# A change to a kernel

A Trainium2 kernel in raw Bass. Each change is traced through the code before it is run; then its result is given, and at the end why.

## The inputs

From the reference program:

~~~python
D_MODEL = 1024
BATCH = 1
SEQ = 256
DEPTH = 1
CHUNK = 64
EPS = 1e-6
NEG_BIG = -1e30
HG_HEADS = 8
HG_DK = 128
HG_DV = 128
HG_QK = HG_HEADS * HG_DK
HG_W = HG_HEADS * HG_DV
ML_HEADS = 4
ML_DQK = 128
ML_DV = 256
ML_CONV = 4
ML_QK = ML_HEADS * ML_DQK
ML_W = ML_HEADS * ML_DV
MB_HEADS = 16
MB_P = 64
MB_GROUPS = 4
MB_N = 128
MB_CONV = 4
MB_W = MB_HEADS * MB_P
MB_CONV_DIM = MB_W + 2 * MB_GROUPS * MB_N
D_FF = 2816
FFN_CONV = 3
N_BRANCH = 3
IN_SPLITS = (HG_QK, HG_QK, HG_W, HG_W,
             2 * ML_QK, ML_W, 2 * ML_HEADS, ML_W,
             MB_W, MB_CONV_DIM, MB_HEADS,
             N_BRANCH * D_MODEL)
N_IN = sum(IN_SPLITS)
DEPTH_2 = 2
GRID_W = 64
CTX_LEN = 256
A_WIDTH = D_MODEL // 4
A_GROUPS = 4
A_GDIM = A_WIDTH // A_GROUPS
CHUNK_2 = 128
B_HEAD_DIM = 64
B_HEADS = (D_MODEL // 2) // B_HEAD_DIM
B_KV_HEADS = B_HEADS // 4
B_WIDTH = B_HEADS * B_HEAD_DIM
WINDOW = 128
BLOCK = 128
C_V_DIM = 64
C_QK_DIM = C_V_DIM // 2
C_HEADS = (D_MODEL // 4) // C_V_DIM
def setup_inputs(seed=0):
    out = dict(first_inputs(seed))
    for name, value in second_inputs(seed + 1).items():
        if name != "x":
            out[name + "_2"] = value
    return out
def setup_inputs(seed=0):
    import zlib
    import numpy as np
    out = dict(_drawn_inputs(seed))
    spreads = {}
    factors = {'hg_norm_g': 3.815,
     'ml_conv_b': 8.0,
     'ml_norm_g': 4.073,
     'mb_conv_b': 4.33,
     'ffn_conv_b': 4.489,
     'b_ada_2': 4.096,
     'norm1_g_2': 8.0,
     'norm2_g_2': 8.0,
     'a_bs_2': 8.0,
     'b_qnorm_2': 8.0,
     'b_knorm_2': 8.0,
     'b_sink_2': 8.0,
     'c_qnorm_2': 8.0,
     'c_knorm_2': 8.0,
     'c_lam_2': 8.0,
     'c_subln_2': 64.0,
     'conv_b_2': 8.0}
    for name, (base, spread) in spreads.items():
        noise = np.random.default_rng([zlib.crc32(name.encode()), seed]).standard_normal(out[name].shape)
        drawn = base * np.exp(spread * noise) if base else spread * noise
        out[name] = jnp.asarray(drawn.astype(out[name].dtype))
    for name, factor in factors.items():
        out[name] = (out[name] * factor).astype(out[name].dtype)
    return out
~~~

## The kernel

This version passes the check below. Parts that the changes do not touch are left out, as marked.

~~~python
from contextlib import ExitStack, contextmanager
import numpy as np
import concourse.bass as bass
from concourse import mybir
F32 = mybir.dt.float32
F32R = mybir.dt.float32r
U8 = mybir.dt.uint8
ALU = mybir.AluOpType
ACT = mybir.ActivationFunctionType
AX = mybir.AxisListType
P = 128
D = 1024
DT = D // P
# ... lines 14 to 53 left out
class Core:
# ... lines 55 to 72 left out
    def phase(self):
        yield self.block
# ... lines 75 to 101 left out
    def split_low(self, eng, g, by):
        c = self.place(g)
        if c is None or self.stream[c][1] != by:
            return
        for i, piece in enumerate(self.pieces(c)):
            eng.wait_ge(self.high_ready.handle, 2 * g + i + 1)
            eng.tensor_tensor(self.low[:, g % 2, piece], self.ring[:, c % RING, piece],
                              self.high[:, g % 2, piece].bitcast(F32), ALU.subtract).then_inc(*self.low_ready[self.stream[c][1]].one())
# ... lines 110 to 148 left out
    for _ in range(n):
# ... lines 150 to 156 left out
        self.core, self.cond, self.select, self.bias, self.result, self.sums = core, cond, select, bias, result, sums
# ... lines 158 to 160 left out
        core, slot = self.core, self.core.ring[:, c % RING, :].rearrange("p (k n) -> p k n", k=DT)
# ... lines 162 to 184 left out
        core, g = self.core, n // self.TOGETHER
# ... lines 186 to 203 left out
        self.core, self.bias, self.result = core, bias, result
# ... lines 205 to 207 left out
        core, slot = self.core, self.core.ring[:, c % RING, :].rearrange("p (j k) -> p j k", j=2)
# ... lines 209 to 228 left out
    def __init__(self, core, name, X, H, streams, ident, bank, idle=None, between=(0, 0, 0)):
        self.core, self.X, self.H, self.streams, self.ident, self.bank = core, X, H, streams, ident, bank
# ... lines 231 to 239 left out
        self.before = {id(x): x.total for x in [self.squared, self.summed, self.rooted, self.turned, self.spread_out, self.folded]
                       + self.valued + self.highed + self.lowed}
# ... lines 242 to 258 left out
        core = self.core
# ... lines 260 to 272 left out
        core = self.core
# ... lines 274 to 285 left out
        core = self.core
# ... lines 287 to 292 left out
        core, per = self.core, self.n // len(biases)
# ... lines 294 to 302 left out
        core = self.core
# ... lines 304 to 427 left out
class AttentionAhead(Hook):
    def __init__(self, core, i, adaM, pv, rows=None):
        self.core, self.i, self.adaM, self.pv, self.rows = core, i, adaM, pv, rows
# ... lines 431 to 437 left out
    def dve(self, dve, link, n):
        core, nc, pv, lamc, scratch = self.core, self.core.nc, self.pv, self.core.lam, self.core.lam[:, 4:]
# ... lines 440 to 445 left out
        if n == (1 if self.i == 0 else 6):
            gains = core.mod_gains
# ... lines 448 to 453 left out
            if self.i == 0:
                fcol = pv("final", DT).rearrange("p a b -> p (a b)")
                link(nc.vector.tensor_tensor(core.first_weight, fcol, fcol, ALU.mult))
                link(nc.vector.tensor_scalar(core.first_weight, core.first_weight, EPS, None, ALU.add))
                link(nc.vector.tensor_tensor(core.first_gain, fcol, gains[:, 0, :, 0], ALU.mult))
# ... lines 459 to 464 left out
    def __init__(self, core, out, X, written):
        self.core, self.out, self.X, self.written, self.stored = core, out, X, written, core.sig("output_stored")
    def sp(self, sp, t):
        sp.wait_ge(*self.written.at(t + 1))
        sp.dma_start(self.out[t * P:(t + 1) * P, :], self.X[:, t, 0:S]).then_inc(*self.stored.dma())
class BranchNorm:
    def __init__(self, core, b, src, gain, gate, roots, per_root, Y):
        self.core, self.b, self.src, self.gain, self.gate, self.roots, self.per, self.Y = core, b, src, gain, gate, roots, per_root, Y
        self.root0 = (0, 4, 6)[b]
        self.squared, self.summed, self.rooted, self.valued, self.high, self.low = (core.sig("branch_" + n) for n in (
            "squared", "summed", "rooted", "valued", "high_ready", "low_ready"))
    def square(self, act, p):
        flat = self.src[:, 2 * p:2 * p + 2, :]
        out = self.core.norm_sq[:, p, :].rearrange("p (a b) -> p a b", a=2)
        self.core.nc.scalar.activation(out, flat, ACT.Square).then_inc(*self.squared.one())
    def sums(self, pe, p, bank):
        nc, psum, sq = self.core.nc, self.core.psum, self.core.norm_sq
        pe.wait_ge(*self.squared.at(4 * self.b + p + 1))
        if self.per == 1:
            mm = nc.tensor.matmul(psum[:, bank, :], self.core.ones[:, :], sq[:, p, :], start=True, stop=True)
        else:
            for i in range(2):
                mm = nc.tensor.matmul(psum[:, bank, p % 2 * S:(p % 2 + 1) * S], self.core.ones[:, :], sq[:, p, i * S:(i + 1) * S],
                                      start=(i == 0), stop=(i == 1), skip_group_check=True)
        mm.then_inc(*self.summed.one())
    def root(self, act, r, bank):
        act.wait_ge(*self.summed.at(4 * self.b + (r + 1) * self.per))
        self.core.nc.scalar.activation(self.roots[r], self.core.psum[:, bank, :], ACT.Sqrt, scale=1.0 / (P * self.per),
                                       bias=self.core.eps[:, 0:1]).then_inc(*self.rooted.one())
    def reciprocal(self, dve, link, r):
        dve.wait_ge(*self.rooted.at(self.root0 + r + 1))
        link(self.core.nc.vector.reciprocal(self.roots[r], self.roots[r]))
    def value(self, dve, link, p):
        nc, r = self.core.nc, p // self.per
        for i in range(2):
            t = 2 * p + i
            o = i * S if self.per == 1 else p % 2 * S
            ins = nc.vector.scalar_tensor_tensor(self.src[:, t, :], self.src[:, t, :], self.gain(t), self.roots[r][:, o:o + S],
                                                 ALU.mult, ALU.mult)
        if self.gate is not None:
            link(ins)
            pair = self.src[:, 2 * p:2 * p + 2, :]
            ins = nc.vector.tensor_tensor(pair, pair, self.gate[:, 2 * p:2 * p + 2, :], ALU.mult)
        ins.then_inc(*self.valued.one())
    def part_high(self, act, p):
        act.wait_ge(*self.valued.at(4 * self.b + p + 1))
        self.core.nc.scalar.activation(self.Y[0][:, 2 * p:2 * p + 2, :], self.src[:, 2 * p:2 * p + 2, :], ACT.Copy)\
            .then_inc(*self.high.one())
    def part_low(self, dve, p):
        dve.wait_ge(*self.high.at(4 * self.b + p + 1))
        self.core.nc.vector.tensor_tensor(self.Y[1][:, 2 * p:2 * p + 2, :], self.src[:, 2 * p:2 * p + 2, :],
                                          self.Y[0][:, 2 * p:2 * p + 2, :].bitcast(F32), ALU.subtract).then_inc(*self.low.one())
def pack_columns(items):
    at, n = {}, 0
    for name, w in items:
        at[name] = (n, w)
        n += w
    return at, n
PARS = [("norm1", DT), ("hg_norm", 1), ("ml_w", 4 * DT), ("ml_b", DT), ("ml_norm", 2), ("mb_w", 4 * 16),
        ("mb_b", 16), ("mb_norm", DT), ("norm2", DT), ("ff_w", 3 * 44), ("ff_b", 44), ("final", DT), ("mb_d", DT),
        ("gate_i", 1), ("gate_f", 1), ("dt_bias", 1), ("a_log", 1), ("cond", 2 * DT)]
for _i in range(LAYERS):
    PARS += [(f"{n}{_i}", w) for n, w in (
        ("norm1_", DT), ("norm2_", DT), ("b_ada", N_ADA), ("cw", 132), ("cb", 44), ("a_bs", 4),
        ("gain_b", 128), ("gain_c", 64), ("subln", 64), ("sink", 8), ("lam", 128))]
PAR_AT, PAR_N = pack_columns(PARS)
CONS = [("ident", P), ("causal", P), ("window", 2 * BANK), ("cos_b", 2 * 64), ("sin_b", 2 * 64),
        ("cos_c", 2 * 32), ("sin_c", 2 * 32)]
CON_AT, CON_N = pack_columns(CONS)
SMALL = [L for L in LEVELS if L <= 16]
LEV_N = (len(SMALL) + 1) * 32
def build(nc, a, out):
    with ExitStack() as ctx:
        core = Core(nc, ctx)
        sb, sig = core.sbuf, core.sig
# ... lines 540 to 559 stand in the diff
            return par[:, o:o + n]
        def pv(name, a_):
            o, w = PAR_AT[name]
            return par[:, o:o + w].rearrange("p (a b) -> p a b", a=a_)
        def cn(name, i=0, n=None):
            o, w = CON_AT[name]
            return con[:, o + i:o + i + (w if n is None else n)]
        def view(o, a_, b_):
            assert o + a_ * b_ <= HYBRID, (o, a_, b_)
            return core.arena[:, o:o + a_ * b_].rearrange("p (a b) -> p a b", a=a_)
        ident = cn("ident")
        causal = cn("causal")
        stream, counts = core.stream, [0, 0]
        NM = N_ADA * P // UNIT
        def modulation_slot():
            layer = 0 if counts[0] < NM else 1
            stream.append(((a["w_ada_2"], a["w_ada_rows"])[layer][counts[layer]], None))
            counts[layer] += 1
        def add(name, idx, low, first, rides=()):
            for i, n in enumerate(idx):
                stream.append((a[name][n], low if i else first))
                if i in rides:
                    modulation_slot()
        w_in_at = {"q": 0, "f": 4, "v": 8, "g": 12, "ml_qk": 16, "ml_v": 20, "ml_o": 24, "z": 28, "xbc": 32,
                   "gate0": 40, "gate1": 44, "gate2": 48}
        for n, (name, u) in enumerate(PLACES):
            src = a["w_in"][w_in_at[name] + u] if name in w_in_at else a["w_" + name][u]
            stream.append((src, "pool" if name in LOW_BY_POOL and n != 1 else "dve"))
            if n in RIDES:
                modulation_slot()
# ... lines 590 to 596 stand in the diff
                for half in range(2):
                    add("w_up_2", range(up0 + FFH * half, up0 + FFH * (half + 1)), "dve", "pool", ROW_RIDES[f"up{half}"])
                    add("w_down_2", range(down0 + half, down0 + 2 * DT, 2), "dve", "dve", ROW_RIDES[f"down{half}"])
            else:
                add("w_up_2", range(up0, up0 + FFT), "dve", "pool")
                add("w_down_2", range(down0, down0 + 2 * DT), "dve", "dve")
        assert counts == [NM, NM]
        with nc.Block() as core.block:
            x_ready = [sig(f"stream_ready_{half}") for half in range(2)]
            par_ready, const_set = sig("parameters_ready"), sig("constants_set")
            @core.block.sync
            def _(sp):
                for half in range(2):
                    sp.dma_start(X[:, 4 * half:4 * half + 4, 0:S], a["x"].rearrange("(k p) t -> p k t", p=P)[:, 4 * half:4 * half + 4, :])\
                        .then_inc(*x_ready[half].dma())
                o_, w_ = CON_AT["ident"]
                sp.dma_start(con[:, o_:o_ + w_], a["con"][:, o_:o_ + w_]).then_inc(*sig("identity_ready").dma())
                core.load(sp, 0)
                sp.dma_start(par[:, :], a["par"]).then_inc(*par_ready.dma())
            @core.block.vector
            def _(dve):
                nc.vector.memset(core.ones[:, :], 1.0)
                spread = [(1 - 0.8 + 0.6 * float(np.exp(-0.3 * i))) ** -2 for i in range(LAYERS)]
                for c, factor in enumerate([1.0, EPS, 64.0, 32.0] + spread):
                    nc.vector.memset(core.eps[:, c:c + 1], EPS * factor)
                nc.vector.memset(cond[:, :, :], 0.0).then_inc(*const_set.one())
            @contextmanager
            def arena(name):
                with nc.sbuf_tensor(name, [P, HYBRID], F32) as core.arena:
                    yield
                core.arena = None
            mod = Modulation(core, cond, select[:, :], pv("b_ada0", N_ADA), adaM[0][:, :, :], mod_sums)
            rows = RowModulation(core, pv("b_ada1", N_ADA), adaM[1])
            norm2 = TokenNorm(core, "second", X, H, [Stream(0, lambda t: pr("norm2", t), None, core.norm_sq)], ident, 3, 7, (3, 3, 6))
            with arena("arena_hybrid"):
                hybrid_block(core, a, X, H, pr, pv, cn, con, view, ident, causal, small, mod, norm2)
            def norms_of(i):
                gains, rt = core.mod_gains, core.norm_rt[:, :].rearrange("p (a b) -> p a b", a=4)
                shift = lambda s_: lambda t: adaM[i][:, t, s_:s_ + 1]
                ctx = Stream(1, lambda t: gains[:, 0, t, 1:2], shift(1), core.norm_sq)
                if i == 0:
                    own = Stream(0, lambda t: core.first_gain[:, t:t + 1], shift(0), rt, core.first_weight)
                    return (TokenNorm(core, "stream", X, H, [own, Stream(0, None, None, rt, own=False)], ident, 6),
                            TokenNorm(core, "context", X, H, [ctx], ident, 7))
                return TokenNorm(core, "stream", X, H, [ctx, Stream(0, lambda t: gains[:, 0, t, 0:1], shift(0), rt)], ident, 6, 7, (4, 3, 7)), None
            written = sig("proj_bank_free")
            xnorm, cnorm = norms_of(0)
            feed_forward(core, "1", X, H, S, norm2, lambda k, t: pr("ff_w", k * 44 + t), lambda t: pr("ff_b", t), 2,
                         lambda i, ps: nc.vector.tensor_tensor(X[:, i, 0:S], ps[:, 0:S], X[:, i, 0:S], ALU.add),
                         (4, 5, 6, 0, 1, 2, 7, 3), {}, sig("unit_done"), (2, 3, 4, 5, 0, 1),
                         [[NormBehind(xnorm, written, {4 * p + 3: p for p in range(4)}), ContextAhead(cnorm, core.eps[:, 0:1]),
                           AttentionAhead(core, 0, adaM[0], pv)]])
            for i in range(LAYERS):
                last = i == LAYERS - 1
                T = S if last else 2 * S
                def residual(part):
                    def f(n_, ps, only=None):
                        for s_ in only or range(T // S):
                            ins = nc.vector.scalar_tensor_tensor(X[:, n_, s_ * S:(s_ + 1) * S], ps[:, s_ * S:(s_ + 1) * S],
                                                                 adaM[i][:, part * DT + n_, s_:s_ + 1], X[:, n_, s_ * S:(s_ + 1) * S],
                                                                 ALU.mult, ALU.add)
                        return ins
                    return f
                side = None if last else rows
                with arena(f"arena_attention{i}"):
                    joined = attention_layer(core, a, i, X, H, pr, pv, cn, view, ident, small, adaM[i], xnorm,
                                             [written.at(n) for n in (-3, -2)])
                with ExitStack() as held:
                    gains, rt = core.mod_gains, core.norm_rt[:, :].rearrange("p (a b) -> p a b", a=4)
                    streams = [Stream(s_, lambda t, s_=s_: gains[:, 1, t, s_:s_ + 1], lambda t, s_=s_: adaM[i][:, 3 * DT + t, s_:s_ + 1],
                                      (core.norm_sq, rt)[s_]) for s_ in range(T // S)]
                    if last:
                        norm2 = TokenNorm(core, "second", X, H, streams, ident, 6, 7, (3, 3, 7))
                    else:
                        norm2 = TwoNorms(TokenNorm(core, "second", X, H, streams[:1], ident, 6),
# ... lines 672 to 687 left out
            @core.block.sync
            def _(sp):
                sp.wait_ge(store.stored.handle, 16 * DT)
def hybrid_block(core, a, X, H, pr, pv, cn, con, view, ident, causal, small, mod, norm2):
# ... lines 692 to 1084 left out
    with core.phase() as block:
        @block.sync
        def _(sp):
            for c in range(1, RING):
                core.load(sp, c)
            sp.dma_start(con[:, P:], a["con"][:, P:]).then_inc(*con_ready.dma())
            sp.dma_start(lv_in, a["levels"]).then_inc(*mk_ready.dma())
            sp.dma_start(flat(wg), a["w_gates"]).then_inc(*wg_ready.dma())
            core.release(sp, UNITS, mod)
            for half in range(2):
                sp.wait_ge(x_ready[half].handle, 16)
            sp.wait_ge(par_ready.handle, 16)
            sp.wait_ge(*ml.low.at(8))
            sp.dma_start(X[:, :, S:2 * S], a["ctx"].rearrange("(k p) t -> p k t", p=P)).then_inc(*sig("context_ready").dma())
            sp.wait_ge(core.sig("constants_ready").handle, 16)
        @block.tensor
# ... lines 1101 to 1182 left out
        @block.scalar
# ... lines 1184 to 1312 left out
        @block.gpsimd
        def _(pool):
            core.split_low(pool, 0, "pool")
            for n in range(1, UNITS):
                core.split_low(pool, n, "pool")
        @block.vector
        def _(dve):
            link = linker(dve, sig("dve_chain"))
            def low(n):
                core.split_low(dve, n, "dve")
# ... lines 1323 to 1445 left out
    core.taken = UNITS
def out_projection(core, a, H, T, operand, order, banks, first_use, residual, norm, eps, side):
    nc, units = core.nc, 4
    acc, free = core.sig("proj_acc_ready"), core.sig("proj_bank_free")
    g0 = core.taken
# ... lines 1451 to 1459 left out
    with core.phase() as block:
        @block.sync
        def _(sp):
            if side:
                for handle, value in first_use[0]:
                    sp.wait_ge(handle, value)
                sp.dma_start(side.rows[:, :, :].rearrange("p a b -> p (a b)"), a["cond_rows"]).then_inc(*side.rows_in.dma())
            core.release(sp, g0 + units, side)
        @block.tensor
        def _(pe):
            for n in range(whole):
                w = core.parts(g0 + n, DT, UNIT)
                for j in range(2):
                    i = 2 * n + j
                    if i >= len(banks):
                        pe.wait_ge(*free.at(i - len(banks) + 1))
                    else:
                        for handle, value in first_use.get(banks[i], ()):
                            pe.wait_ge(handle, value)
                    for at, k in enumerate(order if i == 0 else range(DT)):
                        if j == 0:
                            core.wait_parts(pe, g0 + n, k, DT)
                        if i == 0:
                            operand(pe, k)
                        mm = product(nc, core.psum[:, banks[i % len(banks)], 0:T], [p[:, k, j * P:(j + 1) * P] for p in w],
                                     [p[:, k, 0:T] for p in H], at == 0, at == DT - 1)
                    mm.then_inc(*acc.one())
                if n >= 1 and not split:
                    norm.sums(pe, n - 1)
            if not split:
                norm.sums(pe, units - 1)
                norm.spread(pe)
            else:
                n, w = whole, core.parts(g0 + whole, DT, UNIT)
                for s_ in range(2):
                    for j in range(2):
                        i = 2 * n + 2 * s_ + j
                        pe.wait_ge(*free.at(i - len(banks) + 1))
                        for k in range(DT):
                            if s_ == 0 and j == 0:
                                core.wait_parts(pe, g0 + n, k, DT)
                            if s_ and j and k == DT // 2:
                                norm.first.spread(pe)
                            mm = product(nc, bank(i)[:, s_ * S:(s_ + 1) * S], [p[:, k, j * P:(j + 1) * P] for p in w],
                                         [p[:, k, s_ * S:(s_ + 1) * S] for p in H], k == 0, k == DT - 1)
                        mm.then_inc(*acc.one())
                        if s_ and j == 0:
                            norm.first.sums(pe, units - 1)
        @block.scalar
        def _(act):
            for n in range(units):
                if n >= 1:
                    act.wait_ge(*acc.at(2 * n))
                core.split_high(act, g0 + n + 1)
                if side and n == 0:
                    act.wait_ge(side.rows_in.handle, 16)
                    core.nc.scalar.activation(side.rows[:, :, :], side.rows[:, :, :], ACT.Silu).then_inc(*side.rows_ready.one())
                if n >= 1:
                    act.wait_ge(*free.at(2 * n))
                    for each in norms:
                        each.square(act, n - 1)
            norms[0].root_table(act)
            act.wait_ge(*free.at(2 * units))
            norms[0].square(act, units - 1)
            norms[0].root(act, eps)
        @block.gpsimd
        def _(pool):
            for n in range(units):
                core.split_low(pool, g0 + n + 1, "pool")
        @block.vector
        def _(dve):
            for n in range(units):
                for each in norms:
                    each.fold(dve, n - 1)
                if n in rides:
                    side.dot(dve, m0 + rides.index(n), core.place(g0 + n) + 1)
                core.split_low(dve, g0 + n + 1, "dve")
                for i in (2 * n, 2 * n + 1):
                    dve.wait_ge(*acc.at(i + 1))
                    residual(i, bank(i), (0,) if n == whole else None).then_inc(*free.one())
            if split:
                dve.wait_ge(*acc.at(2 * units + 1))
                residual(2 * units - 2, bank(2 * units), (1,)).then_inc(*free.one())
            norms[0].reciprocal(dve)
# ... lines 1544 to 1547 left out
def feed_forward(core, tag, X, H, T, norm, cw, cb, lead, residual, up_banks, first_use, done_before, down_banks, hooks, side=None, rest=None):
# ... lines 1549 to 1573 left out
def up(core, H, T, first, n_units, lead_tap, conv3, tmp, uh, ul, norm, banks, first_use, done_before, side=None, rides=(), rest=None):
# ... lines 1575 to 1581 left out
    g0 = core.taken
# ... lines 1583 to 1586 left out
    with core.phase() as block:
        @block.sync
        def _(sp):
            core.release(sp, g0 + n_units, side)
        @block.tensor
        def _(pe):
            for n in range(n_units):
                w = core.parts(g0 + n, DT, UNIT)
                together = norm is not None and n == 0
                if together and split:
                    for j in range(2):
                        for handle, value in first_use.get(banks[j], ()):
                            pe.wait_ge(handle, value)
                    for s_, each in enumerate((norm.first, norm.later)):
                        cols = slice(s_ * S, (s_ + 1) * S)
                        for k in range(DT):
                            if s_ == 0:
                                core.wait_parts(pe, g0, k, DT)
                            each.operand(pe, k)
                            for j in range(2):
                                mm = product(nc, bank(j)[:, cols], [p[:, k, j * P:(j + 1) * P] for p in w],
                                             [p[:, k, cols] for p in H], k == 0, k == DT - 1)
                                if s_ and k == DT - 1:
                                    mm.then_inc(*acc.one())
                            if s_ == 0 and k == 4:
                                norm.later.sums(pe, DT // 2 - 1)
                            if s_ == 0 and k == 6:
                                norm.later.spread(pe)
                    continue
                for a_ in range(2 * DT):
                    k, j = (a_ // 2, a_ % 2) if together else (a_ % DT, a_ // DT)
                    i = 2 * n + j
                    if k == 0 and i >= len(banks):
                        pe.wait_ge(*free.at(i - len(banks) + 1))
                    elif k == 0:
                        for handle, value in first_use.get(banks[i], ()):
                            pe.wait_ge(handle, value)
                    if j == 0:
                        core.wait_parts(pe, g0 + n, k, DT)
                        if together:
                            norm.operand(pe, k)
                    mm = product(nc, bank(i)[:, 0:T], [p[:, k, j * P:(j + 1) * P] for p in w],
                                 [p[:, k, 0:T] for p in H], k == 0, k == DT - 1)
                    if k == DT - 1:
                        mm.then_inc(*acc.one())
        @block.vector
        def _(dve):
            link = linker(dve, core.sig("dve_chain"))
            def multiply(n):
                dve.wait_ge(*sil.at(n + 1))
                g = tmp[:, 2 * (n % 2), :]
                link(nc.vector.tensor_tensor(g, g, tmp[:, 2 * (n % 2) + 1, :], ALU.mult))
                dve.sem_inc(*prod.one())
            def convolve(n, j):
                i = 2 * n + j
                dve.wait_ge(*tap.at(i + 1))
                conv3(link, first + n + FFT * j, tmp[:, 2 * (n % 2) + j, :], bank(i))
                dve.sem_inc(*free.one())
                if j == 0:
                    dve.sem_inc(*filt.one())
            if norm and split:
                norm.parts(dve, rest[0])
            elif norm:
                norm.parts(dve)
            for n in range(n_units + 1):
                if n:
                    convolve(n - 1, 1)
                if n < n_units:
                    core.split_low(dve, g0 + n + 1, "dve")
                if n:
                    multiply(n - 1)
                if n in rides:
                    side.dot(dve, m0 + rides.index(n), core.place(g0 + n) + 1)
                if n < n_units:
                    convolve(n, 0)
        @block.scalar
        def _(act):
            def first_tap(n, j):
                i = 2 * n + j
                w, b = lead_tap(first + n + FFT * j)
                act.wait_ge(*acc.at(i + 1))
                if n >= 2 and j == 0:
                    act.wait_ge(*lo.at(n - 1))
                elif j == 0 and lo.base:
                    act.wait_ge(*lo.at(0))
                nc.scalar.activation(tmp[:, 2 * (n % 2) + j, :], bank(i)[:, 0:T], ACT.Identity, bias=b, scale=w)\
                    .then_inc(*tap.one())
            def first_weights():
                act.wait_ge(*done_before.at(0))
                core.split_high(act, g0 + 1)
            if norm and split:
                norm.highs(act, rest[1].at(1), first_weights)
            else:
                first_weights()
                if norm:
                    norm.highs(act)
            for n in range(n_units + 1):
                if n:
                    first_tap(n - 1, 1)
                if 0 < n < n_units:
                    core.split_high(act, g0 + n + 1)
                if n:
                    g = tmp[:, 2 * ((n - 1) % 2), :]
                    act.wait_ge(*filt.at(n))
                    nc.scalar.activation(g, g, ACT.Silu).then_inc(*sil.one())
                if n < n_units:
                    first_tap(n, 0)
                if n:
                    act.wait_ge(*prod.at(n))
                    nc.scalar.activation(uh[:, n - 1, :], tmp[:, 2 * ((n - 1) % 2), :], ACT.Copy).then_inc(*hi.one())
        @block.gpsimd
        def _(pool):
            for n in range(n_units):
                pool.wait_ge(*hi.at(n + 1))
                nc.gpsimd.tensor_tensor(ul[:, n, :], tmp[:, 2 * (n % 2), :], uh[:, n, :].bitcast(F32), ALU.subtract)\
                    .then_inc(*lo.one())
def down(core, u, T, both, banks, first_use, residual, hooks, side, rides):
# ... lines 1704 to 1708 left out
    g0 = core.taken
# ... lines 1710 to 1716 left out
    with core.phase() as block:
        @block.sync
        def _(sp):
            for n in range(units):
                core.release(sp, g0 + n + 1, side)
                for hook in hooks if n % per == per - 1 else ():
                    hook.sp(sp, n // per)
        @block.tensor
        def _(pe):
            for n in range(units):
                t, h = n // per, n % per
                w = core.parts(g0 + n, FFH, P)
                if h == 0 and t >= len(banks):
                    pe.wait_ge(*free.at(t - len(banks) + 1))
                elif h == 0:
                    for handle, value in first_use.get(banks[t], ()):
                        pe.wait_ge(handle, value)
                for k in range(FFH):
                    core.wait_parts(pe, g0 + n, k, FFH)
                    if t == 0:
                        pe.wait_ge(*lo.at(FFH * h + k + 1 - kept))
                    mm = product(nc, bank(t)[:, 0:T], [p[:, k, :] for p in w], [p[:, FFH * h + k, 0:T] for p in u],
                                 h == 0 and k == 0, h == per - 1 and k == FFH - 1)
                mm.then_inc(*(acc if h == per - 1 else past).one())
                for hook in hooks:
                    hook.pe(pe, n)
            for hook in hooks:
                hook.pe(pe, units)
        @block.scalar
        def _(act):
            for n in range(units):
                t, h = n // per, n % per
                if n and h:
                    act.wait_ge(*past.at(t + 1))
                elif n:
                    act.wait_ge(*acc.at(t))
                core.split_high(act, g0 + n + 1)
                for hook in hooks:
                    hook.act(act, n)
            for hook in hooks:
                hook.act(act, units)
        @block.gpsimd
        def _(pool):
            for n in range(units):
                core.split_low(pool, g0 + n + 1, "pool")
        @block.vector
        def _(dve):
            link = linker(dve, core.sig("dve_chain"))
            for n in range(units):
                t, h = n // per, n % per
                if n == 0:
                    core.split_low(dve, g0 + 1, "dve")
                if n in rides:
                    side.dot(dve, m0 + rides.index(n), core.place(g0 + n) + 1)
                if n:
                    core.split_low(dve, g0 + n + 1, "dve")
                if h == per - 1:
                    dve.wait_ge(*acc.at(t + 1))
                    residual(t, bank(t)).then_inc(*free.one())
                for hook in hooks:
                    hook.dve(dve, link, n)
def attention_layer(core, a, i, X, H, pr, pv, cn, view, ident, small, adaM, norm, banks_read):
# ... lines 1779 to 1783 left out
    ORDER = (6, 5, 7, 4, 2, 3, 1, 0)
# ... lines 1785 to 1789 left out
    LAST = [max(s for s, (u, _) in enumerate(HU) if u == w) for w in ORDER]
    FIRST = [min(s for s, (u, _) in enumerate(HU) if u == w) for w in ORDER]
    slot_c, slot_b, slot_a = LAST[1], LAST[5], LAST[6]
    S0 = slot_c + 3
    g0 = core.taken
    core.taken += len(ORDER)
# ... lines 1796 to 1812 left out
        at += a_ * b_
        return v_
    zq, zk, zcq, zck, zau, zav = (take(NT, w) for w in (512, 128, 256, 256, 256, 256))
    TT = take(9, 512)
    bv1 = take(NT, 2 * 65).rearrange("p t (h c) -> p t h c", h=2)
    cv = take(NT, 4 * 64)
    ws_t = take(1, 512)[:, 0]
    OB, OC = take(8, 65), take(4, 64)
    ETx = take(4, 512)
    ET = ETx.rearrange("p (u g) k -> p u g k", u=2)
    cols = take(1, 512)[:, 0]
    used = 0
    def columns_of(*shape):
        nonlocal used
        n = int(np.prod(shape))
        v_ = cols[:, used:used + n]
        used += n
        return v_ if len(shape) == 1 else v_.rearrange("p (a b) -> p a b", a=shape[0])
    ssq, ssk, sscq, ssck, ssav = (columns_of(NT, w) for w in (8, 2, 8, 8, 4))
    nrq, nrcq = columns_of(NT, 8), columns_of(NT, 8)
    mx, nb = columns_of(2 * U), columns_of(2 * U)
    tot, subs = columns_of(NT, 8), columns_of(NT, 4)
    csum, crec, cmix = columns_of(NT, 8), columns_of(NT, 8), columns_of(NT, 4)
    nsink = columns_of(8)
    E = core.norm_rt[:, :].rearrange("p (u g k) -> p u g k", u=2, g=2)
    r2 = core.norm_sq[:, :, :].rearrange("p a b -> p (a b)")
    tmp, sq = r2[:, 0:1024], r2[:, 1024:2048].rearrange("p (a b) -> p a b", a=2)
    lamc = core.lam
    wsT = ws_t.rearrange("p (g q) -> p g q", g=4)
    done, act_read, reduced = sig("half_unit_done"), sig("half_unit_read"), sig("squares_reduced")
    ws_in = sig("spatial_weights_ready")
    root_b, root_c, root_a = sig("roots_b"), sig("roots_c"), sig("roots_a")
    prep_b, prep_c, prep_a = sig("prepared_b"), sig("prepared_c"), sig("prepared_a")
    tu, tu_act, tu_dve = sig("turned"), sig("turned_read_by_act"), sig("turned_read_by_dve")
    scr, mxr, exr, tb, tbc, ov, ovr = (sig(n) for n in (
        "at_scores_ready", "at_max_ready", "at_exp_ready", "at_turned", "at_turned_read", "at_out_ready", "at_out_read"))
    snk, snk_exp = sig("sinks_added"), sig("sinks_exp")
    su, su_read = sig("side_written"), sig("side_read")
    b_done, c_done, sub_s = sig("b_normed"), sig("c_joined"), sig("subln_steps")
    ones_r, final_done, mixed = sig("ones_ready"), sig("final_norm_done"), sig("maps_mixed")
    SQUARED = (4, 2, 3, 6, 5, 1)
    def squares_before(s):
        return sum(1 for u, _ in HU[:s] if u in SQUARED)
    def long(u):
        return units[u][1] < 2
    def two_turns(u):
        return units[u][0] == "B" and long(u)
    def turns_before(u):
        return sum(2 if two_turns(x) else 1 for x in range(u) if units[x])
    def keys(u):
        return (0, 512) if long(u) else (S, S)
    SIDE = [("mix", 0), ("mix", 1)] + [("cat", j) for j in (0, 1, 6, 7, 2, 3, 4, 5)]
    def side_at(st):
        return range(6, len(SIDE)) if st == TAIL[-1] else [st - TAIL[0] - 3] if 3 <= st - TAIL[0] < 9 else []
    def side_bank(n):
        return n % 2 if n < 8 else n - 4
    def rope(dve, link, zz, n, w, t, kind, m):
        f = w // 4
        cosv = cn("cos_" + kind, t * w, w).unsqueeze(1).broadcast_to([P, n, w])
        sinv = cn("sin_" + kind, t * w, w).rearrange("p (x e f) -> p x e f", x=2, e=2)
        m1 = m[:, 0:n * w].rearrange("p (n w) -> p n w", n=n)
        m2 = m[:, n * w:2 * n * w].rearrange("p (n w) -> p n w", n=n)
        z5, m5 = (v_.rearrange("p n (x e f) -> p n x e f", x=2, e=2) for v_ in (zz, m2))
        nc.vector.tensor_tensor(m1, zz, cosv, ALU.mult)
        for e in range(2):
            ins = nc.vector.tensor_tensor(m5[:, :, :, e, :], z5[:, :, :, 1 - e, :],
                                          sinv[:, :, e, :].unsqueeze(1).broadcast_to([P, n, 2, f]), ALU.mult)
        link(ins)
        link(nc.vector.tensor_tensor(zz, m1, m2, ALU.add))
    def zq_heads(t, g):
        return zq[:, t, :].rearrange("p (j g c) -> p g j c", j=4, g=2)[:, g]
    with core.phase() as block:
        @block.sync
        def _(sp):
            sp.wait_ge(*sig("proj_acc_ready").at(0))
            sp.dma_start(ws_t, a["a_ws"][i]).then_inc(*ws_in.dma())
            core.release(sp, g0 + len(ORDER))
            sp.wait_ge(*ws_in.at(16))
        @block.tensor
        def _(pe):
            def scores(u):
                kind, t, h = units[u]
                k0, nk = keys(u)
                bank = 2 + 2 * (u % 2)
                if u >= 2:
                    pe.wait_ge(*exr.at(rank(u - 1)))
                if u in (0, 1):
                    pe.wait_ge(*tu_act.at(2))
                    pe.wait_ge(*tu_dve.at(2))
                if u in (B0, B0 + 1):
                    pe.wait_ge(*tu_act.at(4))
                    pe.wait_ge(*tu_dve.at(4))
                if u == B0 + 3:
                    pe.wait_ge(*tu_act.at(5))
                for m in range(2):
                    if kind == "B":
                        r, n, jq, jk = 64 * m, 64, h, 4
                    else:
                        r, n, jq, jk = 64 * (h % 2) + 32 * m, 32, 5 + h // 2, 7 + h // 2
                    mm = nc.tensor.matmul(psum[:, bank + m, 0:nk], TT[r:r + n, jq, t * P:(t + 1) * P],
                                          TT[r:r + n, jk, k0:k0 + nk], start=True, stop=True, tile_position=(r, 0))
                mm.then_inc(*scr.one())
            def turn(u, second):
                kind, t, h = units[u]
                nk = keys(u)[1]
                if second and not two_turns(u):
                    return
                use = turns_before(u) + second
                if kind == "C":
                    pe.wait_ge(*mixed.at(rank(u + 1)))
                elif not second:
                    pe.wait_ge(*exr.at(rank(u + 1)))
                if use:
                    pe.wait_ge(*tbc.at(use))
                if u == B0:
                    pe.wait_ge(*tu_act.at(5))
                for m in (0,) if kind == "C" else (second,) if long(u) else (0, 1):
                    for kt in range(nk // P):
                        c = kt * P if long(u) else m * S + kt * P
                        mm = nc.tensor.transpose(psum[:, 6, c:c + P], E[:, u % 2, m, kt * P:(kt + 1) * P], ident)
                mm.then_inc(*tb.one())
            def values(u):
                kind, t, h = units[u]
                k0, nk = keys(u)
                pe.wait_ge(*tbc.at(turns_before(u + 1)))
                if rank(u):
                    pe.wait_ge(*ovr.at(rank(u)))
                if u == B0:
                    pe.wait_ge(*ones_r.at(1))
                for m in range(2 if kind == "B" else 1):
                    for kt in range(nk // P):
                        if kind == "B":
                            o_, v_ = psum[:, 7, 65 * m:65 * m + 65], bv1[:, k0 // P + kt, m, :]
                        else:
                            o_, v_ = psum[:, 7, 0:64], cv[:, k0 // P + kt, 64 * h:64 * h + 64]
                        mm = column_groups(nc, o_, ET[:, u % 2, m, kt * P:(kt + 1) * P], v_, kt == 0, kt == nk // P - 1)
                mm.then_inc(*ov.one())
            def first_part(st):
                if real(st - 2):
                    turn(st - 2, 0)
                if real(st):
                    scores(st)
            def second_part(st):
                if real(st - 2):
                    turn(st - 2, 1)
                if real(st - 3):
                    values(st - 3)
            def turn_c():
                pe.wait_ge(*prep_c.at(1))
                if not last:
                    pe.wait_ge(*final_done.at(1))
                for j in range(4):
                    src = (zcq if j < 2 else zck)[:, :, j % 2 * P:(j % 2 + 1) * P]
                    for t in range(NQ if j < 2 else NT):
                        mm = nc.tensor.transpose(psum[:, 2 + j, t * P:(t + 1) * P], src[:, t, :], ident)
# ... lines 1968 to 2026 left out
            for s in range(NS):
                w_, half = HU[s]
                g = ORDER.index(w_)
                w = core.parts(g0 + g, DT, UNIT)
# ... lines 2031 to 2037 left out
                for a_ in range(2 * DT):
                    k, e = (a_ // 2, a_ % 2) if by_part else (a_ % DT, a_ // DT)
                    t = 2 * half + e
                    if s == FIRST[g] and e == 0:
                        core.wait_parts(pe, g0 + g, k, DT)
# ... lines 2043 to 2060 left out
        @block.scalar
        def _(act):
# ... lines 2063 to 2091 left out
            def high(g):
                if g >= 2:
                    act.wait_ge(*done.at(LAST[g - 2] + 1))
                core.split_high(act, g0 + g)
# ... lines 2096 to 2155 left out
            for s in range(NS + 1):
# ... lines 2157 to 2168 left out
                for g in range(2, len(ORDER) + 1):
# ... lines 2170 to 2194 left out
        @block.vector
        def _(dve):
# ... lines 2197 to 2353 left out
            if last:
                parts(0)
                core.split_low(dve, g0 + 1, "dve")
                parts(1)
            else:
                core.split_low(dve, g0 + 1, "dve")
# ... lines 2360 to 2363 left out
            for s in range(NS + 1):
# ... lines 2365 to 2378 left out
                for g in range(2, len(ORDER) + 1):
                    if LAST[g - 2] + 1 == s:
                        core.split_low(dve, g0 + g, "dve")
# ... lines 2382 to 2453 left out
def lay_out(i):
# ... lines 2455 to 2483 left out
    return {
# ... lines 2485 to 2491 left out
        "cond_rows": np.broadcast_to(np.concatenate([np.asarray(i["c_2"])[0], np.asarray(i["c_ctx_2"])])[None], (P, 2 * D)), "w_in_2": units_of(i["w_in_2"]),
# ... lines 2493 to 2507 left out
~~~

## The check

Each version is built for the chip and then run in the instruction-level simulator with its race detector on. The run must end, and the outputs must be finite and agree with the reference within bounds. A version can fail by a data race, a semaphore race, a deadlock, NaN or inf, wrong values, a read of memory that it has not written, or a refusal by the build. The simulator fills memory that was never written with NaN and refuses most reads of bytes that still belong to an earlier tile. The race detector takes semaphore waits and drains, with what follows from them, as order. Queue order serves between TensorE's matmuls and transposes, except in the row-tile case below; on another engine it does not order a compute instruction's write after an earlier compute instruction's read, whatever the distance. It also counts as data races, when nothing orders them, two engines on one PSUM bank and 32-partition quadrant, reads included; two matmuls from different row tiles of one tiling mode into one bank and quadrant; and two Pool instructions in which different Q7 cores both read or both write the same 16 partitions, the cores being counted from each operand's start partition. A wait on an engine's compute instruction covers its earlier compute instructions. Most reads of SBUF or PSUM bytes last written under another tensor's name are refused, padding included.

## Change 1, to the kernel above

~~~diff
--- before.py
+++ after.py
@@ -540,20 +540,20 @@
         par = sb("par", [P, PAR_N])
         con = sb("con", [P, CON_N])
         X = sb("X", [P, DT, 2 * S])
-        core.first_gain, core.first_weight = (sb(n, [P, DT])[:, :] for n in ("first_gain", "first_weight"))
-        core.mod_gains = sb("mod_gains", [P, 2, DT, 2])
         H = tuple(sb(n, [P, DT, 2 * S], F32R) for n in ("h_high", "h_low"))
         core.ones = sb("ones", [P, P])
         core.eps = sb("eps", [P, 4 + LAYERS])
         core.norm_sq = sb("norm_sq", [P, 4, 512])
         core.norm_rt = sb("norm_rt", [P, 2048])
         core.norm_tokens = sb("norm_tokens", [P, 8])
+        core.first_gain, core.first_weight = (sb(n, [P, DT])[:, :] for n in ("first_gain", "first_weight"))
         adaM = [sb(f"modulation{i}", [P, N_ADA, 2]) for i in range(LAYERS)]
         cond = sb("cond", [P, DT, 30 + Modulation.ROWS])
         mod_sums = core.mod_sums = sb("mod_sums", [P, 2, UNIT])
         select = sb("select", [P, Modulation.ROWS])
         small = sb("small", [P, 64])
         core.gate_columns = sb("gate_columns", [P, ST, 3, MB_H])
+        core.mod_gains = sb("mod_gains", [P, 2, DT, 2])
         core.lam = sb("lam", [P, 4 + 64])
         def pr(name, i=0, n=1):
             o = PAR_AT[name][0] + i
@@ -590,7 +590,7 @@
         add("w_up", range(FFT), "dve", "dve")
         add("w_down", range(2 * DT), "dve", "dve")
         for i in range(LAYERS):
-            add("w_in_2", [8 * i + n for n in (6, 5, 7, 4, 2, 3, 1, 0)], "dve", "pool")
+            add("w_in_2", [8 * i + n for n in (6, 5, 7, 4, 2, 3, 1, 0)], "pool", "pool")
             add("w_out_2", range(4 * i, 4 * i + 4), "pool" if i else "dve", "dve", ROW_RIDES["out"] if i == 0 else ())
             up0, down0 = FFT * i, 2 * DT * i
             if i < LAYERS - 1:
~~~

### Trace

1. The diff, in order.
 - Hunk 1 moves SBUF declarations in `build`: `first_gain`/`first_weight` ([128, 8] each) go below `norm_tokens`, and `mod_gains` ([128, 2, 8, 2]) goes below `gate_columns`. Shapes and names are unchanged.
 - Hunk 2 changes the `w_in_2` call of `add`: the argument `low` goes from "dve" to "pool", while `first` stays "pool". It touches the second field of the stream entries, read by `split_low` as `self.stream[c][1]`, and with it the semaphore choice `self.low_ready[self.stream[c][1]]`.

2. Hunk 1, space. Before and after, the moved tensors take 32 + 32 + 128 bytes per partition. The sum is the same; only offsets move. Sizes are whole multiples of 32 bytes, so fp32 alignment holds. No growth, so no space question arises.

3. Hunk 1, names. Is any moved name read before it exists? `core.first_gain` and `core.first_weight` are written in `AttentionAhead.dve` and read through `norms_of(0)`. `core.mod_gains` is read in `norms_of` and in the loop over layers. All of that stands after `with nc.Block()`, and the declarations still come earlier in `build`. Between the old and new places stand only other `sb(...)` calls, `adaM`, `select` and `small`, none of which uses the moved names. `core.first_gain, core.first_weight = (...)` still unpacks two views. The writers are untouched, so this closes.

4. Hunk 2, the entries. `stream.append((a[name][n], low if i else first))` with eight indices (6, 5, 7, 4, 2, 3, 1, 0):
 - before: unit 0 "pool", units 1 to 7 "dve";
 - after: units 0 to 7 all "pool".
 The order and count of entries do not change, so `place(g)` and `counts == [NM, NM]` are unaffected. `rides` is empty here.

5. Who splits unit 0 of layer 0? Its global number is `g0` of `attention_layer`, the unit that follows the last `w_down`. In `down`, at n = units − 1, the Pool block calls `core.split_low(pool, g0 + n + 1, "pool")`, which reaches exactly that unit. It was "pool" before and still is. Good.

6. Who splits unit 1? In `attention_layer` the printed calls are on the Vector engine: `core.split_low(dve, g0 + 1, "dve")`, in both branches of `if last`, then for g in 2..8, `if LAST[g - 2] + 1 == s: core.split_low(dve, g0 + g, "dve")`. In `split_low`, `if c is None or self.stream[c][1] != by: return`. With the entry "pool" and `by` "dve" the call returns at once: no wait, no `tensor_tensor`, no increment. For g = 1 it returns; for a middle unit g = 4 it returns; for g = 7 it returns. For g = 8 the unit is the first of `w_out_2`, marked "dve", and it still runs.

7. Could a Pool block elsewhere take them? In the preceding `down` the Pool loop ends at `g0 + units`, which is unit 0 of the attention. In the following `out_projection` the Pool loop begins at its own `g0 + 0 + 1`, the second unit of `w_out_2`. The printed blocks of `attention_layer` are sync, tensor, scalar and vector; none runs on Pool. Lines 2382 to 2453 are left out, and so are the bodies of `wait_parts` and `parts`. On the printed lines, units 1 to 7 have no splitter.

8. What does that do to TensorE? At `s == FIRST[g] and e == 0` it runs `core.wait_parts(pe, g0 + g, k, DT)`, and the product takes the parts `core.parts(g0 + g, DT, UNIT)`, the high and low tiles. For unit 5 (g = 1) the low part is announced only by the increment in `split_low`. With no such increment, the wait for the low part cannot be met. `done`, which `high` awaits through `done.at(LAST[g - 2] + 1)`, then stops advancing for later units, so ScalarE stalls; Vector stalls on later projection results. Could later increments of the "pool" semaphore release it? They come from Pool in `out_projection`, whose first split waits on `high_ready` for a unit beyond all the attention units, and ScalarE is stuck before it. No.

9. Could stale data be read instead? That needs `wait_parts` to omit the low wait for "pool" units. Unit 0 and the units of `hybrid_block` are "pool" units whose splits run on another engine than the product, so an ordered low part is required there; the wait is needed in the passing code. A read of old low bytes is thus the lesser possibility.

10. Weighing: the declaration moves are harmless. The engine tag of seven units per layer no longer agrees with the engine that calls the split, certain on every schedule. The forecast is that the run stops in the first attention layer at the second `w_in_2` unit, with TensorE waiting for ever.

Verdict before the run: it deadlocks (chance of passing: 6 in 100).

### Result

The version deadlocked.

~~~text
DeadlockException: Deadlock detected!
simulate(): machine quiescent with 46 timeline(s) still parked — deadlock:
  core 0 I-11603: parked on SemWait { wait: SyncWait { sync_type: semaphore, id: 224, ant_name: Some("half_unit_done"), wait_mode: sem_ge_imm, wait_value: Some(2), wait_reg: None }, receive_overhead_ns: 8 }
  core 0 I-12009: parked on SemWait { wait: SyncWait { sync_type: semaphore, id: 225, ant_name: Some("half_unit_read"), wait_mode: sem_ge_imm, wait_value: Some(2), wait_reg: None }, receive_overhead_ns: 7 }
  core 0 I-12936: parked on SemWait { wait: SyncWait { sync_type: semaphore, id: 103, ant_name: Some("weights_high_ready"), wait_mode: sem_ge_imm, wait_value: Some(237), wait_reg: None }, receive_overhead_ns: 35 }
  core 0 I-9691: parked on SemWait { wait: SyncWait { sync_type: semaphore, id: 104, ant_name: Some("weights_low_ready_pool"), wait_mode: sem_ge_imm, wait_value: Some(42), wait_reg: None }, receive_overhead_ns: 0 }
  core 0 I-9767: parked on SemWait { wait: SyncWait { sync_type: semaphore, id: 104, ant_name: Some("weights_low_ready_pool"), wait_mode: sem_ge_imm, wait_value: Some(41), wait_reg: None }, receive_overhead_ns: 29 }
[cut]
~~~

## Trying a fix

Steps 6 to 8 found it. `weights_low_ready_pool` is awaited at 41 and 42, two counts past 40, likely by TensorE and sync at unit 1. Its tag is "pool", but no printed Pool block splits units 1 to 7. A repair can supply those Pool splits, in both layers; the list is cut.

~~~diff
--- before.py
+++ after.py
@@ -1889,4 +1889,8 @@
             core.release(sp, g0 + len(ORDER))
             sp.wait_ge(*ws_in.at(16))
+        @block.gpsimd
+        def _(pool):
+            for n in range(1, len(ORDER)):
+                core.split_low(pool, g0 + n, "pool")
         @block.tensor
         def _(pe):
~~~

Pool now splits units 1 to 7 in stream order, between the splits of `down` and `out_projection`. Each piece waits for `high_ready`; from unit 2 on, `high` has waited for `done` of the unit two earlier, so the old low bytes are free. Unit 8 stays on Vector. The risk is a left-out access that leaned on Vector's low increments for order, or a left-out count tied to them. No space is added, so a pass is likely. Chance of passing: 80 in 100.

The patched version passed the check.

The run confirms that Pool splits for units 1 to 7 end the deadlock and bring no race; the patched version was not run on a chip. The patch cures the fault and gives up no part of the change. That sync holds one of the two waits is a guess at left-out lines. The Vector calls for units 1 to 7 still stand and return at once; removing them would be tidying.

## Why change 1 failed

The rule that decides the case is the code's, in `split_low`: a unit's mark must equal the `by` that the call passes, or the call does nothing. Before the change units 1 to 7 were "dve" and the Vector calls passed "dve". The Trainium skill's page on debugging hangs lists unsatisfiable semaphore waits as a cause, so a chip would hang too (not run).

The trace in hindsight. The forecast was right. Steps 6 and 7 decided it. One statement is too wide: step 9 calls the units of `hybrid_block` "pool" units, but `build` marks them so only where `name in LOW_BY_POOL and n != 1`, and the others "dve"; its argument needs only some of them. Recounted: 32 + 32 + 128 bytes, entries 1 to 7 changed from "dve" to "pool", and `out_projection` of layer 0, whose own units are all "dve", so that Pool's first real split there is the first `w_up_2` unit, as step 8 needs. Steps 8 and 9 inferred the low-part wait without the body of `wait_parts`; the parked waits on the low semaphore bear it out, and the deadlock disposes of the stale-read alternative. Step 7 left open a splitter in unprinted lines; the deadlock settles that none served the parts first awaited, and the patched version passes with the missing Pool calls added.

To carry over. When a change reassigns work by a tag that a helper compares with its caller, list for every retagged unit the call that passes the new tag, and check that it can run without first needing the end of a wait that its own increment must satisfy.
